# A change to a kernel

A Trainium2 kernel in Tile. Each change is traced through the code before it is run; then its result is given, and at the end why.

## The inputs

From the reference program:

~~~python
D_MODEL = 1024
BATCH = 1
SEQ = 256
DEPTH = 2
CHUNK = 64
MEM_LEN = 256
QBLOCK = 128
EPS = 1e-6
DIFF_HEADS = 4
DIFF_DK = 64
DIFF_DV = 2 * DIFF_DK
DIFF_SCALE = DIFF_DK ** -0.5
MLA_HEADS = 4
MLA_NOPE = 128
MLA_ROPE = 64
MLA_DV = 128
MLA_Q_LORA = 256
MLA_KV_LORA = 128
MLA_SCALE = (MLA_NOPE + MLA_ROPE) ** -0.5
ROPE_BASE = 10000.0
EVEN_SPLITS = (DIFF_HEADS * 2 * DIFF_DK, DIFF_HEADS * 2 * DIFF_DK, DIFF_HEADS * DIFF_DV, MLA_Q_LORA, MLA_KV_LORA, MLA_ROPE)
EVEN_IN = sum(EVEN_SPLITS)
EVEN_MIX = DIFF_HEADS * DIFF_DV + MLA_HEADS * MLA_DV
SB_HEADS = 16
SB_DH = 64
SB_WIDTH = SB_HEADS * SB_DH
SB_SCALE = SB_DH ** -0.5
XA_HEADS = 4
XA_DH = D_MODEL // XA_HEADS
D_FF = 4 * D_MODEL
N_EVEN = (DEPTH + 1) // 2
N_ODD = DEPTH // 2
kernel_name = 'chunk_causal_hybrid_diff_mla_stickbreak'
_drawn_inputs = setup_inputs
def setup_inputs(seed: int = 0) -> dict:
    key = jax.random.key(seed)
    ks = iter(jax.random.split(key, 40))
    def nrm(shape, scale):
        return jax.random.normal(next(ks), shape, jnp.float32) * scale
    def gain(shape):
        return 1.0 + nrm(shape, 0.02)
    L, E, O, D = DEPTH, N_EVEN, N_ODD, D_MODEL
    return {
        'x': nrm((BATCH, SEQ, D), 1.0),
        'mem': nrm((BATCH, MEM_LEN, D), 1.0),
        'ev_norm': gain((E, D)),
        'ev_w_in': nrm((E, D, EVEN_IN), D ** -0.5),
        'diff_lq1': nrm((E, DIFF_DK), 0.1),
        'diff_lk1': nrm((E, DIFF_DK), 0.1),
        'diff_lq2': nrm((E, DIFF_DK), 0.1),
        'diff_lk2': nrm((E, DIFF_DK), 0.1),
        'diff_subln': gain((E, DIFF_DV)),
        'mla_g_cq': gain((E, MLA_Q_LORA)),
        'mla_w_uq': nrm((E, MLA_Q_LORA, MLA_HEADS * (MLA_NOPE + MLA_ROPE)), MLA_Q_LORA ** -0.5),
        'mla_g_ckv': gain((E, MLA_KV_LORA)),
        'mla_w_ukv': nrm((E, MLA_KV_LORA, MLA_HEADS * (MLA_NOPE + MLA_DV)), MLA_KV_LORA ** -0.5),
        'ev_w_out': nrm((E, EVEN_MIX, D), EVEN_MIX ** -0.5),
        'od_norm': gain((O, D)),
        'sb_w_in': nrm((O, D, 3 * SB_WIDTH), D ** -0.5),
        'sb_w_out': nrm((O, SB_WIDTH, D), SB_WIDTH ** -0.5),
        'xa_norm': gain((L, D)),
        'xa_mem_norm': gain((L, D)),
        'xa_wq': nrm((L, D, D), D ** -0.5),
        'xa_wkv': nrm((L, D, 2 * D), D ** -0.5),
        'xa_wo': nrm((L, D, D), D ** -0.5),
        'mlp_norm': gain((L, D)),
        'mlp_w1': nrm((L, D, D_FF), D ** -0.5),
        'mlp_w2': nrm((L, D_FF, D), D_FF ** -0.5),
        'final_norm': gain((D,)),
    }
def setup_inputs(seed=0):
    import zlib
    import numpy as np
    out = dict(_drawn_inputs(seed))
    spreads = {}
    factors = {'ev_norm': 2.723,
     'diff_lk1': 3.028,
     'diff_lq2': 3.193,
     'diff_subln': 4.658,
     'mla_g_cq': 8.0,
     'mla_g_ckv': 8.0,
     'od_norm': 6.231,
     'xa_norm': 8.0,
     'xa_mem_norm': 8.0,
     'final_norm': 2.793}
    for name, (base, spread) in spreads.items():
        noise = np.random.default_rng([zlib.crc32(name.encode()), seed]).standard_normal(out[name].shape)
        drawn = base * np.exp(spread * noise) if base else spread * noise
        out[name] = __import__('jax').numpy.asarray(drawn.astype(out[name].dtype))
    for name, factor in factors.items():
        out[name] = (out[name] * factor).astype(out[name].dtype)
    return out
~~~

## The kernel

This version passes the check below.

~~~python
from contextlib import ExitStack
import numpy as np
import concourse.bass as bass
import concourse.tile as tile
from concourse import mybir
from concourse._compat import with_exitstack
F32 = mybir.dt.float32
F32R = mybir.dt.float32r
AF = mybir.ActivationFunctionType
ALU = mybir.AluOpType
AX = mybir.AxisListType
P = 128
T = 256
D = 1024
KT = D // P
EPS = 1e-6
NEG = -1.0e30
LAMBDA_INIT = 0.8 - 0.6
MLA_SCALE = 192.0 ** -0.5
C_ID, C_PERM, C_ONE = 0, 128, 256
C_COS, C_SIN = 384, 640
C_ALIBI = 896
C_MLA = 1920
C_SB = 2176
C_SCAN = 2304
C_END = 2688
G_EV, G_XA, G_MLP, G_OD, G_FIN, G_MEM = 0, (8, 32), (16, 40), 24, 48, (56, 64)
G_SUB, G_CQ, G_CKV = 72, 73, 75
G_END = 76
class Split:
    def __init__(self, kb):
        self.hi = kb.act.tile([P, KT, T], F32R, name="act_hi", tag="act")
        self.lo = kb.act.tile([P, KT, T], F32R, name="act_lo", tag="act")
class Norm(Split):
    def __init__(self, kb, gain, sums=True):
        super().__init__(kb)
        self.kb, self.gain, self.sums, self.acc = kb, gain, sums, None
    def part(self, src, kt):
        nc = self.kb.nc
        g = self.kb.gains[:, self.gain + kt:self.gain + kt + 1]
        nc.scalar.activation(out=self.hi[:, kt, :], in_=src, func=AF.Copy, scale=g)
        nc.vector.scalar_tensor_tensor(out=self.lo[:, kt, :], in0=src, scalar=g,
                                       in1=self.hi[:, kt, :].bitcast(F32),
                                       op0=ALU.mult, op1=ALU.subtract)
        if self.sums:
            self.square(src)
    def square(self, src):
        kb = self.kb
        nc = kb.nc
        sq = kb.t1("sq")
        nc.scalar.activation(out=sq, in_=src, func=AF.Square)
        if self.acc is None:
            self.acc = sq
        else:
            nc.gpsimd.tensor_tensor(out=self.acc, in0=self.acc, in1=sq, op=ALU.add)
    def finish(self, nat=True, out=None):
        return self.kb.rsqrt_mean([self.acc], D, nat=nat, out=out)
class Final:
    def __init__(self, kb):
        self.kb = kb
        self.y = kb.act.tile([P, KT, T], F32, name="y", tag="act")
        self.sqs = []
    def part(self, src, kt):
        kb = self.kb
        nc = kb.nc
        sq = kb.t1("sqf")
        nc.scalar.activation(out=sq, in_=src, func=AF.Square)
        nc.scalar.activation(out=self.y[:, kt, :], in_=src, func=AF.Copy,
                             scale=kb.gains[:, G_FIN + kt:G_FIN + kt + 1])
        if kt == 0:
            self.acc = sq
        elif kt < KT - 2:
            nc.vector.tensor_tensor(out=self.acc, in0=self.acc, in1=sq, op=ALU.add)
        else:
            if kt == KT - 2:
                self.ps = kb.ps("sm")
                nc.tensor.matmul(self.ps[:, 0:T], lhsT=kb.ones, rhs=self.acc, start=True, stop=False)
            nc.tensor.matmul(self.ps[:, 0:T], lhsT=kb.ones, rhs=sq, start=False, stop=kt == KT - 1)
class Builder:
    def __init__(self, ctx, tc, aps, out):
        self.tc, self.nc, self.aps, self.out = tc, tc.nc, aps, out
        pool = lambda name, bufs, **kw: ctx.enter_context(tc.tile_pool(name=name, bufs=bufs, **kw))
        self.const = pool("const", 1)
        self.raw = pool("raw", 4)
        self.whp = pool("whp", 4)
        self.wlp = pool("wlp", 4)
        self.act = pool("act", 10)
        self.k1 = pool("k1", 10)
        self.k2 = pool("k2", 10)
        self.k4 = pool("k4", 5)
        self.rt = pool("rt", 3)
        self.tiny = pool("tiny", 16)
        self.psum = pool("psum", 1, space=bass.MemoryType.PSUM)
        self.banks = dict(mm=3, sc=2, tr=1, po=1, sm=1)
    def t1(self, name):
        return self.k1.tile([P, T], F32, name=name, tag="k1")
    def t2(self, name, dt=F32):
        return self.k2.tile([P, 2, T], dt, name=name, tag="k2")
    def tn(self, name):
        return self.tiny.tile([P, 8], F32, name=name, tag="tiny")
    def ps(self, tag):
        return self.psum.tile([P, 512], F32, name="ps_" + tag, tag=tag, bufs=self.banks[tag])
    def ps2(self, tag):
        return self.ps(tag).rearrange("p (a b) -> p a b", a=2)
    def unit(self, name, i, width=1024):
        return self.unit_split(self.unit_load(name, i, width), 2)
    def unit_load(self, name, i, width=1024, parts=1):
        raw = self.raw.tile([P, 1024], F32, name="raw", tag="raw")[:, :width]
        w = width // parts
        for c in range(0, width, w):
            self.nc.sync.dma_start(out=raw[:, c:c + w], in_=self.aps[name][i][:, c:c + w])
        return raw
    def unit_split(self, raw, parts=1):
        nc = self.nc
        width = raw.shape[-1]
        wh = self.whp.tile([P, 1024], F32R, name="wh", tag="wh")[:, :width]
        wl = self.wlp.tile([P, 1024], F32R, name="wl", tag="wl")[:, :width]
        w = width // parts
        for c in range(0, width, w):
            s = slice(c, c + w)
            nc.scalar.copy(out=wh[:, s], in_=raw[:, s])
            nc.vector.tensor_tensor(out=wl[:, s], in0=raw[:, s], in1=wh[:, s].bitcast(F32),
                                    op=ALU.subtract)
        return wh, wl
    def passes(self, out, pairs, start=True, stop=True, **kw):
        n = len(pairs)
        for i, ((lh, ll), (rh, rl)) in enumerate(pairs):
            mm = self.nc.tensor.matmul
            mm(out, lhsT=lh, rhs=rh, start=start and i == 0, stop=False, **kw)
            mm(out, lhsT=lh, rhs=rl, start=False, stop=False, **kw)
            mm(out, lhsT=ll, rhs=rh, start=False, stop=stop and i == n - 1, **kw)
    def split_into(self, hi, lo, src):
        self.nc.scalar.copy(out=hi, in_=src)
        self.nc.vector.tensor_tensor(out=lo, in0=src, in1=hi.bitcast(F32), op=ALU.subtract)
    def rsqrt_mean(self, accs, n, w=T, nat=True, out=None):
        ps = self.ps("sm")
        for i, a in enumerate(accs):
            self.nc.tensor.matmul(ps[:, 0:w], lhsT=self.ones, rhs=a, start=i == 0,
                                  stop=i == len(accs) - 1)
        return self.rsqrt_of(ps, n, w, nat, out)
    def rsqrt_of(self, ps, n, w=T, nat=False, out=None):
        nc = self.nc
        if out is not None:
            r = out
        elif w == T:
            r = self.rt.tile([P, 258], F32, name="r", tag="rt")
        else:
            r = self.k2.tile([P, 512], F32, name="r", tag="k2")
        ms = self.k2.tile([P, 512], F32, name="ms", tag="k2")[:, :w]
        y = self.k2.tile([P, 512], F32, name="y", tag="k2")[:, :w]
        nc.scalar.activation(out=y, in_=ps[:, 0:w], func=AF.Ln, scale=1.0 / n, bias=self.eps)
        nc.vector.tensor_scalar(out=ms, in0=ps[:, 0:w], scalar1=1.0 / n, scalar2=EPS,
                                op0=ALU.mult, op1=ALU.add)
        nc.scalar.activation(out=y, in_=y, func=AF.Exp, scale=-0.5)
        nc.vector.tensor_tensor(out=ms, in0=ms, in1=y, op=ALU.mult)
        nc.vector.scalar_tensor_tensor(out=ms, in0=ms, scalar=-0.5, in1=y, op0=ALU.mult, op1=ALU.mult)
        nc.vector.scalar_tensor_tensor(out=r[:, 0:w], in0=ms, scalar=1.5, in1=y, op0=ALU.add,
                                       op1=ALU.mult)
        if nat:
            pt = self.ps("sm")
            for tt in range(2):
                nc.tensor.transpose(out=pt[:, tt * P:(tt + 1) * P], in_=r[:, tt * P:(tt + 1) * P],
                                    identity=self.ident)
            nc.vector.tensor_copy(out=r[:, T:T + 2], in_=pt[:, 0:T:P])
        return r
    def bc2(self, r):
        return r[:, None, 0:T].broadcast_to([P, 2, T])
    def proj_t(self, units, n, ps, i):
        wh, wl = units
        self.passes(ps[:, i, :], [((wh[:, kt * P:(kt + 1) * P], wl[:, kt * P:(kt + 1) * P]),
                                   (n.hi[:, kt, :], n.lo[:, kt, :])) for kt in range(KT)])
    def proj_pair(self, name, i, n):
        ps = self.ps2("mm")
        for k in range(2):
            self.proj_t(self.unit(name, i + k), n, ps, k)
        return ps
    def proj_nat(self, name, i, n):
        ps = self.ps2("mm")
        halves = [self.unit(name, i), self.unit(name, i + 1)]
        for tt in range(2):
            pairs = []
            for kt in range(KT):
                wh, wl = halves[kt // 4]
                s = slice((kt % 4) * T, (kt % 4 + 1) * T)
                ts = slice(tt * P, (tt + 1) * P)
                pairs.append(((n.hi[:, kt, ts], n.lo[:, kt, ts]), (wh[:, s], wl[:, s])))
            self.passes(ps[:, tt, :], pairs)
        return ps
    def evac_nat(self, dst, ps, r):
        for tt in range(2):
            self.nc.scalar.activation(out=dst[:, tt, :], in_=ps[:, tt, :], func=AF.Copy,
                                      scale=r[:, T + tt:T + tt + 1])
    def out_proj(self, name, o, nxt):
        for nt in range(KT):
            u = self.unit(name, nt)
            ps = self.ps2("mm")
            self.proj_t(u, o, ps, 0)
            h = self.hT[:, nt, :]
            self.nc.vector.tensor_tensor(out=h, in0=ps[:, 0, :], in1=h, op=ALU.add)
            nxt.part(h, nt)
    def mem_start(self, l):
        raws = []
        for i in range(2):
            m = self.raw.tile([P, 1024], F32, name="raw", tag="raw")
            self.nc.sync.dma_start(out=m, in_=self.aps["memT"][i])
            raws.append(m)
        n = self.mem_norm[l] = Norm(self, G_MEM[l], sums=l == 0)
        for kt in range(KT):
            n.part(raws[kt // 4][:, (kt % 4) * T:(kt % 4 + 1) * T], kt)
        if l == 0:
            self.rm = self.const.tile([P, 258], F32, name="rm")
            n.finish(out=self.rm)
        self.kT[l] = self.act.tile([P, KT, T], F32, name="kT", tag="act")
        self.vN[l] = self.act.tile([P, 2, D], F32, name="vN", tag="act")
        self.kv_todo[l] = list(range(8))
    def fill(self, l, count):
        nc = self.nc
        for _ in range(count):
            if not self.kv_todo[l]:
                return
            i = self.kv_todo[l].pop(0)
            n = self.mem_norm[l]
            if i < 4:
                ps = self.proj_pair("xkv%d" % l, 2 * i, n)
                nc.vector.tensor_tensor(out=self.kT[l][:, 2 * i:2 * i + 2, :], in0=ps,
                                        in1=self.bc2(self.rm), op=ALU.mult)
            else:
                ps = self.proj_nat("xkv%d" % l, 2 * i, n)
                c = (i - 4) * T
                self.evac_nat(self.vN[l][:, :, c:c + T], ps, self.rm)
    def transposes(self, p2):
        nc = self.nc
        pT = self.k4.tile([P, 2, 384], F32, name="pT", tag="k4")
        for hh in range(2):
            ps = self.ps("tr")
            for b in range(3):
                nc.tensor.transpose(out=ps[:, b * P:(b + 1) * P], in_=p2[:, hh, b * P:(b + 1) * P],
                                    identity=self.ident)
            nc.scalar.copy(out=pT[:, hh, :], in_=ps[:, 0:384])
        return pT
    def pv(self, out, pT, v0, v1):
        nc = self.nc
        nc.tensor.matmul(out, lhsT=v0, rhs=pT[:, 0:T], start=True, stop=False)
        nc.tensor.matmul(out[:, P:T], lhsT=v1, rhs=pT[:, T:384], start=False, stop=True)
    def softmax_rows(self, ps, tabs, scale, normalise):
        nc = self.nc
        lg = self.k4.tile([P, 2, 384], F32, name="lg", tag="k4")
        mx, nm, sums, inv = self.tn("mx"), self.tn("nm"), self.tn("sums"), self.tn("inv")
        seg = ((0, 128), (128, 384))
        for hh in range(2):
            for tt, (a, b) in enumerate(seg):
                nc.vector.tensor_tensor_reduce(out=lg[:, hh, a:b], in0=ps[hh][:, a:b],
                                               in1=tabs[hh][:, 256 - (b - a):256], scale=1.0,
                                               scalar=-3.0e38, op0=ALU.add, op1=ALU.max,
                                               accum_out=mx[:, 2 * hh + tt:2 * hh + tt + 1])
        nc.vector.tensor_scalar(out=nm[:, 0:4], in0=mx[:, 0:4], scalar1=-scale, scalar2=None,
                                op0=ALU.mult)
        for hh in range(2):
            for tt, (a, b) in enumerate(seg):
                c = 2 * hh + tt
                nc.scalar.activation(out=lg[:, hh, a:b], in_=lg[:, hh, a:b], func=AF.Exp,
                                     bias=nm[:, c:c + 1], scale=scale,
                                     accum_out=sums[:, c:c + 1])
        nc.vector.reciprocal(out=inv[:, 0:4], in_=sums[:, 0:4])
        if normalise:
            for hh in range(2):
                for tt, (a, b) in enumerate(seg):
                    c = 2 * hh + tt
                    nc.vector.tensor_scalar(out=lg[:, hh, a:b], in0=lg[:, hh, a:b],
                                            scalar1=inv[:, c:c + 1], scalar2=None, op0=ALU.mult)
        return lg, inv
    def scores(self, parts):
        ps = self.ps("sc")
        n = len(parts)
        for tt, (a, b, s) in enumerate(((0, 128, 128), (128, 384, 256))):
            for i, (q, k) in enumerate(parts):
                self.nc.tensor.matmul(ps[:, a:b], lhsT=q[:, tt * P:(tt + 1) * P], rhs=k[:, 0:s],
                                      start=i == 0, stop=i == n - 1)
        return ps
    def rope(self, dst, x, w):
        nc = self.nc
        ps = self.ps2("sm")
        nc.tensor.matmul(ps[:, 0:w, :], lhsT=self.perm, rhs=x[:, 0:w, :], start=True, stop=True)
        z = self.t2("rope_z")
        cos = self.cos[:, None, :].broadcast_to([P, w, T])
        sin = self.sin[:, None, :].broadcast_to([P, w, T])
        nc.vector.tensor_tensor(out=z[:, 0:w, :], in0=ps[:, 0:w, :], in1=sin, op=ALU.mult)
        nc.vector.tensor_tensor(out=x[:, 0:w, :], in0=x[:, 0:w, :], in1=cos, op=ALU.mult)
        for rows in dst:
            rs = slice(*rows[0])
            nc.vector.tensor_tensor(out=rows[1], in0=x[rs, 0:w, :], in1=z[rs, 0:w, :], op=ALU.add)
    def mixer0(self, n, nxt, first):
        nc = self.nc
        r = n.finish()
        ps_cq = self.ps2("mm")
        for i in range(2):
            self.proj_t(first[i], n, ps_cq, i)
        ps_kv = self.proj_pair("w_in0", 2, n)
        cq = self.t2("cq")
        nc.vector.tensor_tensor(out=cq, in0=ps_cq, in1=self.bc2(r), op=ALU.mult)
        ckr = self.t2("ckr")
        nc.vector.tensor_tensor(out=ckr, in0=ps_kv, in1=self.bc2(r), op=ALU.mult)
        def latent(x, w, gain):
            hi, lo = self.t2("lat_hi", F32R), self.t2("lat_lo", F32R)
            sq = self.t2("lat_sq")
            nc.scalar.activation(out=sq[:, 0:w, :], in_=x[:, 0:w, :], func=AF.Square)
            for i in range(w):
                g = self.gains[:, gain + i:gain + i + 1]
                nc.scalar.activation(out=hi[:, i, :], in_=x[:, i, :], func=AF.Copy, scale=g)
                nc.vector.scalar_tensor_tensor(out=lo[:, i, :], in0=x[:, i, :], scalar=g,
                                               in1=hi[:, i, :].bitcast(F32),
                                               op0=ALU.mult, op1=ALU.subtract)
            return hi, lo, self.rsqrt_mean([sq[:, i, :] for i in range(w)], P * w, nat=w == 1)
        ch, cl, r_ckv = latent(ckr, 1, G_CKV)
        qh, ql, r_cq = latent(cq, 2, G_CQ)
        def diff_proj(pr):
            ps = self.proj_nat("w_in0", 4 + 6 * pr, n)
            av = self.t2("av")
            self.evac_nat(av, ps, r)
            ps = self.proj_pair("w_in0", 6 + 6 * pr, n)
            q = self.t2("dq")
            nc.vector.scalar_tensor_tensor(out=q, in0=ps, scalar=0.125, in1=self.bc2(r),
                                           op0=ALU.mult, op1=ALU.mult)
            ps = self.proj_pair("w_in0", 8 + 6 * pr, n)
            k = self.t2("dk")
            nc.vector.tensor_tensor(out=k, in0=ps, in1=self.bc2(r), op=ALU.mult)
            return q, k, av
        d0 = diff_proj(0)
        self.late_constants()
        uh, ul = self.unit("w_ukv", 0)
        qk = self.act.tile([P, KT, T], F32, name="mla_qk", tag="act")
        qn, kn = qk[:, 0:4, :], qk[:, 4:8, :]
        qv = self.act.tile([P, KT, T], F32, name="mla_qv", tag="act")
        qr, vb = qv[:, 0:4, :], qv[:, 4:8, :].rearrange("p (a b) c -> p a (b c)", a=2)
        for pr in range(2):
            ps = self.ps2("mm")
            for i in range(2):
                s = slice((2 * pr + i) * P, (2 * pr + i + 1) * P)
                self.passes(ps[:, i, :], [((uh[:, s], ul[:, s]), (ch[:, 0, :], cl[:, 0, :]))])
            nc.vector.tensor_tensor(out=kn[:, 2 * pr:2 * pr + 2, :], in0=ps, in1=self.bc2(r_ckv),
                                    op=ALU.mult)
        for tt in range(2):
            ps = self.ps("mm")
            ts = slice(tt * P, (tt + 1) * P)
            self.passes(ps, [((ch[:, 0, ts], cl[:, 0, ts]), (uh[:, 512:1024], ul[:, 512:1024]))])
            nc.scalar.activation(out=vb[:, tt, :], in_=ps, func=AF.Copy,
                                 scale=r_ckv[:, T + tt:T + tt + 1])
        uh, ul = self.unit("w_uqn", 0)
        for pr in range(2):
            ps = self.ps2("mm")
            for i in range(2):
                pairs = []
                for k in range(2):
                    s = slice(k * 512 + (2 * pr + i) * P, k * 512 + (2 * pr + i + 1) * P)
                    pairs.append(((uh[:, s], ul[:, s]), (qh[:, k, :], ql[:, k, :])))
                self.passes(ps[:, i, :], pairs)
            nc.vector.tensor_tensor(out=qn[:, 2 * pr:2 * pr + 2, :], in0=ps, in1=self.bc2(r_cq),
                                    op=ALU.mult)
        uh, ul = self.unit("w_uqr", 0, 512)
        ps = self.ps2("mm")
        for i in range(2):
            pairs = []
            for k in range(2):
                s = slice(k * 256 + i * P, k * 256 + (i + 1) * P)
                pairs.append(((uh[:, s], ul[:, s]), (qh[:, k, :], ql[:, k, :])))
            self.passes(ps[:, i, :], pairs)
        qx = self.t2("qx")
        nc.vector.tensor_tensor(out=qx, in0=ps, in1=self.bc2(r_cq), op=ALU.mult)
        nc.gpsimd.memset(qr, 0.0)
        self.rope([((0, 64), qr[0:64, 0::2, :]), ((64, 128), qr[64:128, 1::2, :])], qx, 2)
        kr = self.t1("kr")
        self.rope([((0, 128), kr[:, None, :])], ckr[:, 1:2, :], 1)
        d1 = diff_proj(1)
        self.mem_start(0)
        o_all = Split(self)
        oh, ol = o_all.hi, o_all.lo
        def mla_pair(pr):
            ps = [self.scores([(qn[:, h, :], kn[:, h, :]), (qr[:, h, :], kr)])
                  for h in (2 * pr, 2 * pr + 1)]
            p2, _ = self.softmax_rows(ps, (self.mla_mask, self.mla_mask), MLA_SCALE, True)
            pT = self.transposes(p2)
            po = self.ps2("po")
            for hh in range(2):
                c = slice((2 * pr + hh) * P, (2 * pr + hh + 1) * P)
                self.pv(po[:, hh, :], pT[:, hh, :], vb[:, 0, c], vb[:, 1, c])
            k = 4 + 2 * pr
            self.split_into(oh[:, k:k + 2, :], ol[:, k:k + 2, :], po)
        def diff_pair(pr, q, k, av):
            pd = self.k4.tile([P, 2, 384], F32, name="pd", tag="k4")
            for hd in range(2):
                h = 2 * pr + hd
                ps = [self.scores([(q[rs, hd, :], k[rs, hd, :])])
                      for rs in (slice(0, 64), slice(64, 128))]
                tab = self.alibi[:, h * T:(h + 1) * T]
                e, inv = self.softmax_rows(ps, (tab, tab), 1.0, False)
                c2 = self.tn("c2")
                nc.vector.tensor_scalar(out=c2[:, 0:2], in0=inv[:, 2:4], scalar1=self.neglam,
                                        scalar2=None, op0=ALU.mult)
                for tt, (a, b) in enumerate(((0, 128), (128, 384))):
                    nc.vector.tensor_scalar(out=e[:, 1, a:b], in0=e[:, 1, a:b],
                                            scalar1=c2[:, tt:tt + 1], scalar2=None, op0=ALU.mult)
                    nc.vector.scalar_tensor_tensor(out=pd[:, hd, a:b], in0=e[:, 0, a:b],
                                                   scalar=inv[:, tt:tt + 1], in1=e[:, 1, a:b],
                                                   op0=ALU.mult, op1=ALU.add)
            pT = self.transposes(pd)
            po = self.ps2("po")
            for hd in range(2):
                c = slice(hd * P, (hd + 1) * P)
                self.pv(po[:, hd, :], pT[:, hd, :], av[:, 0, c], av[:, 1, c])
            o = self.t2("do")
            nc.scalar.copy(out=o, in_=po)
            sq = self.t2("dsq")
            nc.scalar.activation(out=sq, in_=po, func=AF.Square)
            rs = self.rsqrt_mean([sq.rearrange("p a b -> p (a b)")], P, w=512, nat=False)
            nc.vector.scalar_tensor_tensor(out=o, in0=o, scalar=self.gsub,
                                           in1=rs.rearrange("p (a b) -> p a b", a=2),
                                           op0=ALU.mult, op1=ALU.mult)
            self.split_into(oh[:, 2 * pr:2 * pr + 2, :], ol[:, 2 * pr:2 * pr + 2, :], o)
        diff_pair(0, *d0)
        mla_pair(0)
        diff_pair(1, *d1)
        mla_pair(1)
        self.fill(0, 8)
        self.out_proj("w_out0", o_all, nxt)
    def mixer1(self, n, nxt):
        nc = self.nc
        o = Split(self)
        r = None
        for g in range(4):
            if r is None:
                r = n.finish()
            ps = self.proj_pair("w_in1", 6 * g, n)
            q = self.t2("sq_q")
            nc.vector.tensor_tensor(out=q, in0=ps, in1=self.bc2(r), op=ALU.mult)
            ps = self.proj_pair("w_in1", 6 * g + 2, n)
            k = self.t2("sq_k")
            nc.vector.tensor_tensor(out=k, in0=ps, in1=self.bc2(r), op=ALU.mult)
            ps = self.proj_nat("w_in1", 6 * g + 4, n)
            v = self.t2("sq_v")
            self.evac_nat(v, ps, r)
            for pp in range(2):
                ps = [self.ps("sc") for _ in range(2)]
                for tt, (a, b, s) in enumerate(((0, 128, 128), (128, 384, 256))):
                    for hh in range(2):
                        rs = slice(64 * hh, 64 * hh + 64)
                        nc.tensor.matmul(ps[hh][:, a:b], lhsT=q[rs, pp, tt * P:(tt + 1) * P],
                                         rhs=k[rs, pp, 0:s], start=True, stop=True)
                beta = self.k4.tile([P, 2, 384], F32, name="beta", tag="k4")
                keep = self.k4.tile([P, 2, 384], F32, name="keep", tag="k4")
                sfx = self.k4.tile([P, 2, 384], F32, name="sfx", tag="k4")
                for hh in range(2):
                    z, bt, kp, c = ps[hh][:, 0:384], beta[:, hh, :], keep[:, hh, :], sfx[:, hh, :]
                    diag = z.rearrange("p (b c) -> p b c", b=3)[:, 0::2, :]
                    nc.vector.tensor_tensor(out=diag, in0=diag, op=ALU.add,
                                            in1=self.sb_mask[:, None, :].broadcast_to([P, 2, P]))
                    nc.scalar.activation(out=kp, in_=z, func=AF.Sigmoid, scale=-0.125)
                    nc.scalar.activation(out=bt, in_=z, func=AF.Sigmoid, scale=0.125)
                    nc.vector.tensor_tensor_scan(out=c[:, ::-1], data0=kp[:, ::-1], data1=self.scan1,
                                                 initial=1.0, op0=ALU.mult, op1=ALU.add)
                    for a, b in ((0, 127), (128, 383)):
                        nc.vector.tensor_tensor(out=bt[:, a:b], in0=bt[:, a:b], in1=c[:, a + 1:b + 1],
                                                op=ALU.mult)
                        nc.gpsimd.memset(bt[:, b:b + 1], 0.0)
                pT = self.transposes(beta)
                po = self.ps("po")[:, 0:T]
                for blk, (a, b, t0) in enumerate(((0, 256, 0), (256, 384, 128))):
                    for hh in range(2):
                        rs = slice(64 * hh, 64 * hh + 64)
                        cs = slice((2 * pp + hh) * 64, (2 * pp + hh) * 64 + 64)
                        nc.tensor.matmul(po[rs, t0:T], lhsT=v[:, blk, cs], rhs=pT[:, hh, a:b],
                                         start=blk == 0, stop=blk == 1)
                kt = 2 * g + pp
                self.split_into(o.hi[:, kt, :], o.lo[:, kt, :], po)
        self.tc.keep_in_program_order(
            nc.scalar.preload_act_table_set("natural_log_exp_and_others"))
        self.fill(1, 2)
        self.out_proj("w_out1", o, nxt)
    def cross(self, l, n, nxt):
        nc = self.nc
        o = Split(self)
        kT, vN = self.kT[l], self.vN[l]
        sc = self.tn("sc")
        r = n.finish()
        nc.vector.tensor_scalar(out=sc[:, 0:2], in0=r[:, T:T + 2], scalar1=1.0 / 16.0, scalar2=None,
                                op0=ALU.mult)
        for pr in range(2):
            ps = []
            for hh in range(2):
                h = 2 * pr + hh
                pq = self.proj_pair("wq%d" % l, 2 * h, n)
                q = self.t2("xq")
                nc.scalar.copy(out=q, in_=pq)
                z = self.ps2("sc")
                for tt in range(2):
                    for i in range(2):
                        nc.tensor.matmul(z[:, tt, :], lhsT=q[:, i, tt * P:(tt + 1) * P],
                                         rhs=kT[:, 2 * h + i, :], start=i == 0, stop=i == 1)
                ps.append(z)
            self.fill(1, 2 if l == 0 else 1)
            pT = self.k4.tile([P, 2, 2, T], F32, name="xpT", tag="k4")
            for hh in range(2):
                z = ps[hh]
                nm, sums, inv = self.tn("nm"), self.tn("sums"), self.tn("inv")
                nc.vector.tensor_reduce(out=nm[:, 0:2], in_=z, axis=AX.X, op=ALU.max, negate=True)
                nc.vector.tensor_tensor(out=nm[:, 0:2], in0=nm[:, 0:2], in1=sc[:, 0:2], op=ALU.mult)
                e = self.t2("xe")
                for tt in range(2):
                    nc.scalar.activation(out=e[:, tt, :], in_=z[:, tt, :], func=AF.Exp,
                                         bias=nm[:, tt:tt + 1], scale=sc[:, tt:tt + 1],
                                         accum_out=sums[:, tt:tt + 1])
                nc.vector.reciprocal(out=inv[:, 0:2], in_=sums[:, 0:2])
                for tt in range(2):
                    nc.vector.tensor_scalar(out=e[:, tt, :], in0=e[:, tt, :],
                                            scalar1=inv[:, tt:tt + 1], scalar2=None, op0=ALU.mult)
                pst = self.ps2("tr")
                for mb in range(2):
                    for tt in range(2):
                        nc.tensor.transpose(out=pst[:, mb, tt * P:(tt + 1) * P],
                                            in_=e[:, tt, mb * P:(mb + 1) * P], identity=self.ident)
                nc.scalar.copy(out=pT[:, hh], in_=pst)
            for hh in range(2):
                h = 2 * pr + hh
                po = self.ps2("po")
                for i in range(2):
                    c = slice(h * T + i * P, h * T + (i + 1) * P)
                    for mb in range(2):
                        nc.tensor.matmul(po[:, i, :], lhsT=vN[:, mb, c], rhs=pT[:, hh, mb, :],
                                         start=mb == 0, stop=mb == 1)
                self.split_into(o.hi[:, 2 * h:2 * h + 2, :], o.lo[:, 2 * h:2 * h + 2, :], po)
        self.out_proj("wo%d" % l, o, nxt)
    def mlp(self, l, n, nxt):
        nc = self.nc
        accs = None
        fs = []
        TAIL = 2
        def w2_part(j, u, nts):
            wh, wl = u
            fh, fl = fs[j // 2]
            i = j % 2
            for nt in nts:
                s = slice(nt * P, (nt + 1) * P)
                out = accs[nt // 2][:, nt % 2, :]
                self.passes(out, [((wh[:, s], wl[:, s]), (fh[:, i, :], fl[:, i, :]))],
                            start=j == 0 and nt % 2 == 0, stop=j == 31, skip_group_check=True)
        r = None
        tail = []
        for j in range(17):
            if j < 16:
                if r is None:
                    r = n.finish(nat=False)
                ps = self.proj_pair("w1_%d" % l, 2 * j, n)
                m = self.t2("m")
                nc.vector.scalar_tensor_tensor(out=m, in0=ps, scalar=0.0, in1=self.bc2(r),
                                               op0=ALU.max, op1=ALU.mult)
                fh, fl = self.t2("fh", F32R), self.t2("fl", F32R)
                nc.scalar.activation(out=fh, in_=m, func=AF.Square)
                nc.vector.tensor_tensor(out=m, in0=m, in1=m, op=ALU.mult)
                nc.vector.tensor_tensor(out=fl, in0=m, in1=fh.bitcast(F32), op=ALU.subtract)
                fs.append((fh, fl))
            if j == 0:
                continue
            if accs is None:
                accs = [self.ps2(tag) for tag in ("sc", "sc", "tr", "po")]
            for k in (2 * j - 2, 2 * j - 1):
                u = self.unit("w2_%d" % l, k)
                if k < 32 - TAIL:
                    w2_part(k, u, range(8))
                else:
                    tail.append((k, u))
        for pr in range(4):
            for k, u in tail:
                w2_part(k, u, (2 * pr, 2 * pr + 1))
            for i in range(2):
                h = self.hT[:, 2 * pr + i, :]
                nc.vector.tensor_tensor(out=h, in0=accs[pr][:, i, :], in1=h,
                                        op=ALU.add)
                nxt.part(h, 2 * pr + i)
    def late_constants(self):
        nc = self.nc
        self.load_c(C_COS, C_END)
        lqk = self.const.tile([P, 4, 64], F32, name="lqk")
        nc.sync.dma_start(out=lqk, in_=self.aps["lam"])
        lam = self.const.tile([P, 4], F32, name="lam")
        prod = self.t1("prod")[:, 0:P].rearrange("p (a b) -> p a b", a=2)
        nc.vector.tensor_tensor(out=prod, in0=lqk[:, 0::2, :], in1=lqk[:, 1::2, :], op=ALU.mult)
        nc.vector.tensor_reduce(out=lam[:, 0:2], in_=prod, axis=AX.X, op=ALU.add)
        nc.scalar.activation(out=lam[:, 0:2], in_=lam[:, 0:2], func=AF.Exp)
        nc.vector.tensor_tensor(out=lam[:, 2:3], in0=lam[:, 0:1], in1=lam[:, 1:2], op=ALU.subtract)
        nc.vector.tensor_scalar(out=lam[:, 2:3], in0=lam[:, 2:3], scalar1=LAMBDA_INIT, scalar2=-1.0,
                                op0=ALU.add, op1=ALU.mult)
        self.neglam = lam[:, 2:3]
        gsub = self.const.tile([P, 1], F32, name="gsub")
        nc.vector.tensor_scalar(out=gsub, in0=self.gains[:, G_SUB:G_SUB + 1],
                                scalar1=1.0 - LAMBDA_INIT, scalar2=None, op0=ALU.mult)
        self.gsub = gsub
    def build(self):
        nc = self.nc
        self.kT, self.vN, self.kv_todo, self.mem_norm = {}, {}, {}, {}
        self.hT = self.const.tile([P, KT, T], F32, name="hT")
        self.gains = self.const.tile([P, G_END], F32, name="gains")
        nc.scalar.preload_act_table_set("natural_log_exp_and_others")
        self.eps = self.const.tile([P, 1], F32, name="eps")
        nc.vector.memset(self.eps, EPS)
        nc.sync.dma_start(out=self.gains, in_=self.aps["gains"])
        load_x = lambda i: nc.sync.dma_start(out=self.hT[:, 2 * i:2 * i + 2, :], in_=self.aps["xT"][i])
        cst = self.const.tile([P, C_END], F32, name="cst")
        load_c = lambda a, b: nc.sync.dma_start(out=cst[:, a:b], in_=self.aps["cst"][:, a:b])
        col = lambda a, w: cst[:, a:a + w]
        self.ident, self.perm, self.ones = col(C_ID, P), col(C_PERM, P), col(C_ONE, P)
        self.cos, self.sin = col(C_COS, T), col(C_SIN, T)
        self.alibi, self.mla_mask = col(C_ALIBI, 4 * T), col(C_MLA, T)
        self.sb_mask, self.scan1 = col(C_SB, P), col(C_SCAN, 384)
        load_x(0)
        w0 = self.unit_load("w_in0", 0, 1024, 2)
        load_x(1)
        load_x(2)
        load_x(3)
        w1 = self.unit_load("w_in0", 1)
        self.load_c = load_c
        load_c(0, C_COS)
        n = Norm(self, G_EV, sums=False)
        first = []
        for kt in range(KT):
            h = self.hT[:, kt, :]
            n.part(h, kt)
            sq = self.t1("sq")
            nc.gpsimd.tensor_tensor(out=sq, in0=h, in1=h, op=ALU.mult)
            if kt == 0:
                n.acc = sq
            else:
                nc.gpsimd.tensor_tensor(out=n.acc, in0=n.acc, in1=sq, op=ALU.add)
            if kt == 1:
                first.append(self.unit_split(w0, 2))
        first.append(self.unit_split(w1))
        xa = Norm(self, G_XA[0])
        self.mixer0(n, xa, first)
        self.mem_start(1)
        ml = Norm(self, G_MLP[0])
        self.cross(0, xa, ml)
        od = Norm(self, G_OD)
        self.mlp(0, ml, od)
        xa = Norm(self, G_XA[1])
        self.mixer1(od, xa)
        ml = Norm(self, G_MLP[1])
        self.cross(1, xa, ml)
        fin = Final(self)
        self.mlp(1, ml, fin)
        r = self.rsqrt_of(fin.ps, D)
        ov = self.out.rearrange("(k p) t -> p k t", p=P)
        rb = r[:, None, 0:T].broadcast_to([P, 2, T])
        for i, (eng, dma) in enumerate(((nc.vector, nc.sync), (nc.vector, nc.scalar),
                                        (nc.vector, nc.sync), (nc.gpsimd, nc.scalar))):
            y = fin.y[:, 2 * i:2 * i + 2, :]
            eng.tensor_tensor(out=y, in0=y, in1=rb, op=ALU.mult)
            dma.dma_start(out=ov[:, 2 * i:2 * i + 2, :], in_=y)
@with_exitstack
def trunk_kernel(ctx: ExitStack, tc: tile.TileContext, aps, out):
    Builder(ctx, tc, aps, out).build()
def _kt_by_cols(w, cols):
    k, n = w.shape
    a = w.reshape(k // P, P, n // cols, cols).transpose(2, 1, 0, 3)
    return np.ascontiguousarray(a).reshape(n // cols, P, (k // P) * cols)
def _t_units(w):
    return _kt_by_cols(w, P)
def _nat_units(w):
    n = w.shape[1]
    a = w.reshape(2, 4, P, n // T, T).transpose(3, 0, 2, 1, 4)
    return np.ascontiguousarray(a).reshape(n // T * 2, P, 1024)
def _row_units(w):
    return np.ascontiguousarray(w).reshape(w.shape[0] // P, P, w.shape[1])
def _constants():
    c = np.zeros((P, C_END), np.float32)
    i = np.arange(P)
    c[i, C_ID + i] = 1.0
    swap = (i // 64) * 64 + (i % 64 + 32) % 64
    c[swap, C_PERM + i] = 1.0
    c[:, C_ONE:C_ONE + P] = 1.0
    inv = np.float32(10000.0) ** (-np.arange(32, dtype=np.float32) / np.float32(32))
    ang = np.arange(T, dtype=np.float32)[None, :] * inv[:, None]
    cos, sin = np.cos(ang), np.sin(ang)
    c[:, C_COS:C_COS + T] = np.concatenate([cos, cos, cos, cos], 0)
    c[:, C_SIN:C_SIN + T] = np.concatenate([-sin, sin, -sin, sin], 0)
    t = np.arange(P, 2 * P)[:, None]
    s = np.arange(T)[None, :]
    hidden = (s // 64) > (t // 64)
    for h in range(4):
        slope = np.float32(2.0 ** (-2.0 * (h + 1)))
        c[:, C_ALIBI + h * T:C_ALIBI + (h + 1) * T] = np.where(
            hidden, np.float32(NEG), -slope * np.abs(t - s).astype(np.float32))
    c[:, C_MLA:C_MLA + T] = np.where(hidden, np.float32(NEG), np.float32(0))
    d = np.arange(P)
    sb = np.where(d[None, :] >= d[:, None], np.float32(NEG), np.float32(0))
    sb[:, P - 1] = -NEG
    c[:, C_SB:C_SB + P] = sb
    last = np.zeros(384, np.float32)
    last[[127, 383]] = 1.0
    c[:, C_SCAN:C_SCAN + 384] = last[::-1]
    return c
def _layout(x, mem, ev_norm, ev_w_in, diff_lq1, diff_lk1, diff_lq2, diff_lk2, diff_subln, mla_g_cq,
            mla_w_uq, mla_g_ckv, mla_w_ukv, ev_w_out, od_norm, sb_w_in, sb_w_out, xa_norm,
            xa_mem_norm, xa_wq, xa_wkv, xa_wo, mlp_norm, mlp_w1, mlp_w2, final_norm):
    a = {}
    a["xT"] = np.ascontiguousarray(
        x[0].T.reshape(4, 2, P, T).transpose(0, 2, 1, 3)).reshape(4, P, 2, T)
    a["memT"] = np.ascontiguousarray(
        mem[0].T.reshape(2, 4, P, T).transpose(0, 2, 1, 3)).reshape(2, P, 1024)
    cols = [ev_norm[0], xa_norm[0], mlp_norm[0], od_norm[0], xa_norm[1], mlp_norm[1], final_norm,
            xa_mem_norm[0], xa_mem_norm[1], diff_subln[0], mla_g_cq[0], mla_g_ckv[0]]
    a["gains"] = np.ascontiguousarray(np.concatenate([c.reshape(-1, P) for c in cols], 0).T)
    a["cst"] = _constants()
    a["lam"] = np.ascontiguousarray(np.broadcast_to(
        np.stack([diff_lq1[0], diff_lk1[0], diff_lq2[0], diff_lk2[0]])[None], (P, 4, 64)))
    w = ev_w_in[0]
    aq, ak, av = w[:, 0:512], w[:, 512:1024], w[:, 1024:1536]
    cq, ckv, kr = w[:, 1536:1792], w[:, 1792:1920], w[:, 1920:1984]
    parts = [_t_units(cq), _t_units(ckv), _t_units(np.concatenate([kr, kr], 1))]
    for pr in range(2):
        s = slice(pr * T, (pr + 1) * T)
        parts += [_nat_units(av[:, s]), _t_units(aq[:, s]), _t_units(ak[:, s])]
    a["w_in0"] = np.concatenate(parts, 0)
    uq = mla_w_uq[0].reshape(256, 4, 192)
    a["w_uqn"] = _kt_by_cols(uq[:, :, :128].reshape(256, 512), 512)
    a["w_uqr"] = _kt_by_cols(uq[:, :, 128:].reshape(256, 256), 256)
    ukv = mla_w_ukv[0].reshape(P, 4, 256)
    a["w_ukv"] = np.concatenate([ukv[:, :, :128].reshape(P, 512),
                                 ukv[:, :, 128:].reshape(P, 512)], 1)[None]
    a["w_out0"] = _t_units(ev_w_out[0])
    w = sb_w_in[0]
    parts = []
    for g in range(4):
        s = slice(g * T, (g + 1) * T)
        parts += [_t_units(w[:, 0:1024][:, s]), _t_units(w[:, 1024:2048][:, s]),
                  _nat_units(w[:, 2048:3072][:, s])]
    a["w_in1"] = np.concatenate(parts, 0)
    a["w_out1"] = _t_units(sb_w_out[0])
    for l in range(2):
        a["wq%d" % l] = _t_units(xa_wq[l])
        a["xkv%d" % l] = np.concatenate([_t_units(xa_wkv[l][:, :D]), _nat_units(xa_wkv[l][:, D:])], 0)
        a["wo%d" % l] = _t_units(xa_wo[l])
        a["w1_%d" % l] = _t_units(mlp_w1[l])
        a["w2_%d" % l] = _row_units(mlp_w2[l])
    return {k: np.ascontiguousarray(v) for k, v in a.items()}
def kernel(**inputs):
    import concourse.bacc as bacc
    from concourse.bass_utils import run_bass_kernel_spmd
    host = _layout(**{k: np.asarray(v) for k, v in inputs.items()})
    nc = bacc.Bacc("TRN2", target_bir_lowering=False, num_devices=1)
    arrays, aps = {}, {}
    for name, a in host.items():
        arrays["in_" + name] = a
        aps[name] = nc.dram_tensor("in_" + name, a.shape, mybir.dt.from_np(a.dtype),
                                   kind="ExternalInput").ap()
    out = nc.dram_tensor("out_T", (D, T), F32, kind="ExternalOutput").ap()
    with tile.TileContext(nc, schedule_with_timeline_sim=True) as tc:
        trunk_kernel(tc, aps, out)
    r = run_bass_kernel_spmd(nc, [arrays], core_ids=[0])
    return np.ascontiguousarray(r.results[0]["out_T"].T)[None]
~~~

## The check

Each version is built for the chip and then run in the instruction-level simulator with its race detector on. The run must end, and the outputs must be finite and agree with the reference within bounds. A version can fail by a data race, a semaphore race, a deadlock, NaN or inf, wrong values, a read of memory that it has not written, or a refusal by the build. The simulator fills memory that was never written with NaN and refuses most reads of bytes that still belong to an earlier tile. Tile gives a tile its slot at its first write; tiles of one tag take their slots in the order in which the code first writes them, while other ready work may be reordered; a deadlock over slots is found when the kernel is built.

## Change 1, to the kernel above

~~~diff
--- before.py
+++ after.py
@@ -65,8 +65,9 @@
         nc = kb.nc
         sq = kb.t1("sqf")
         nc.scalar.activation(out=sq, in_=src, func=AF.Square)
-        nc.scalar.activation(out=self.y[:, kt, :], in_=src, func=AF.Copy,
-                             scale=kb.gains[:, G_FIN + kt:G_FIN + kt + 1])
+        nc.gpsimd.tensor_scalar(out=self.y[:, kt, :], in0=src,
+                                scalar1=kb.gains[:, G_FIN + kt:G_FIN + kt + 1], scalar2=0.0,
+                                op0=ALU.mult, op1=ALU.add)
         if kt == 0:
             self.acc = sq
         elif kt < KT - 2:
@@ -85,9 +86,9 @@
         self.whp = pool("whp", 4)
         self.wlp = pool("wlp", 4)
         self.act = pool("act", 10)
-        self.k1 = pool("k1", 10)
+        self.k1 = pool("k1", 6)
         self.k2 = pool("k2", 10)
-        self.k4 = pool("k4", 5)
+        self.k4 = pool("k4", 6)
         self.rt = pool("rt", 3)
         self.tiny = pool("tiny", 16)
         self.psum = pool("psum", 1, space=bass.MemoryType.PSUM)
@@ -132,6 +133,10 @@
     def split_into(self, hi, lo, src):
         self.nc.scalar.copy(out=hi, in_=src)
         self.nc.vector.tensor_tensor(out=lo, in0=src, in1=hi.bitcast(F32), op=ALU.subtract)
+    def split2(self, name, src):
+        hl = self.k4.tile([P, 4, T], F32R, name=name, tag="k4")
+        self.split_into(hl[:, 0:2, :], hl[:, 2:4, :], src)
+        return hl[:, 0:2, :], hl[:, 2:4, :]
     def rsqrt_mean(self, accs, n, w=T, nat=True, out=None):
         ps = self.ps("sm")
         for i, a in enumerate(accs):
@@ -484,20 +489,22 @@
         nc.vector.tensor_scalar(out=sc[:, 0:2], in0=r[:, T:T + 2], scalar1=1.0 / 16.0, scalar2=None,
                                 op0=ALU.mult)
         for pr in range(2):
-            ps = []
+            ps, vs = [], []
             for hh in range(2):
                 h = 2 * pr + hh
+                kh, kl = self.split2("xk", kT[:, 2 * h:2 * h + 2, :])
+                vs.append(self.split2("xv", vN[:, :, h * T:(h + 1) * T]))
                 pq = self.proj_pair("wq%d" % l, 2 * h, n)
-                q = self.t2("xq")
-                nc.scalar.copy(out=q, in_=pq)
+                qh, ql = self.t2("xqh", F32R), self.t2("xql", F32R)
+                self.split_into(qh, ql, pq)
                 z = self.ps2("sc")
                 for tt in range(2):
-                    for i in range(2):
-                        nc.tensor.matmul(z[:, tt, :], lhsT=q[:, i, tt * P:(tt + 1) * P],
-                                         rhs=kT[:, 2 * h + i, :], start=i == 0, stop=i == 1)
+                    ts = slice(tt * P, (tt + 1) * P)
+                    self.passes(z[:, tt, :], [((qh[:, i, ts], ql[:, i, ts]), (kh[:, i, :], kl[:, i, :]))
+                                              for i in range(2)])
                 ps.append(z)
-            self.fill(1, 2 if l == 0 else 1)
-            pT = self.k4.tile([P, 2, 2, T], F32, name="xpT", tag="k4")
+            if l == 0 or pr == 0:
+                self.fill(1, 2)
             for hh in range(2):
                 z = ps[hh]
                 nm, sums, inv = self.tn("nm"), self.tn("sums"), self.tn("inv")
@@ -517,15 +524,14 @@
                     for tt in range(2):
                         nc.tensor.transpose(out=pst[:, mb, tt * P:(tt + 1) * P],
                                             in_=e[:, tt, mb * P:(mb + 1) * P], identity=self.ident)
-                nc.scalar.copy(out=pT[:, hh], in_=pst)
-            for hh in range(2):
                 h = 2 * pr + hh
+                vh, vl = vs[hh]
+                ph, pl = self.split2("xp", pst)
                 po = self.ps2("po")
                 for i in range(2):
-                    c = slice(h * T + i * P, h * T + (i + 1) * P)
-                    for mb in range(2):
-                        nc.tensor.matmul(po[:, i, :], lhsT=vN[:, mb, c], rhs=pT[:, hh, mb, :],
-                                         start=mb == 0, stop=mb == 1)
+                    c = slice(i * P, (i + 1) * P)
+                    self.passes(po[:, i, :], [((vh[:, mb, c], vl[:, mb, c]), (ph[:, mb, :], pl[:, mb, :]))
+                                              for mb in range(2)])
                 self.split_into(o.hi[:, 2 * h:2 * h + 2, :], o.lo[:, 2 * h:2 * h + 2, :], po)
         self.out_proj("wo%d" % l, o, nxt)
     def mlp(self, l, n, nxt):
~~~

### Trace

1. The diff, hunk by hunk.
- `Final.part`: the write of `self.y[:, kt, :]` (tag `act`) moves from ScalarE to GpSimd `tensor_scalar`.
- Pools: `k1` goes from 10 to 6 slots, `k4` from 5 to 6.
- New `split2`: one `k4` tile `[P, 4, T]` F32R, halves 0:2 and 2:4.
- `cross`, scores: splits of `kT` (`xk`), `vN` (`xv`) and q (`xqh`, `xql`, tag `k2`). The `sc` bank is filled through `passes`.
- `cross`, fill: `fill(1, 2 if l == 0 else 1)` becomes `if l == 0 or pr == 0: self.fill(1, 2)`.
- `cross`, output: `xpT` is replaced by `xp` split from the `tr` bank. The po loop joins the softmax loop.

2. GpSimd op. `src` is `h = self.hT[:, 2 * pr + i, :]` from `mlp`, an SBUF tile, not `accs`. `y` and `gains` are SBUF too. The Trainium skill's PSUM page bars GpSimd from PSUM, and no operand lies there. `scalar1` is a `[P, 1]` F32 pointer and `scalar2` the immediate 0.0; x*g+0 equals the former scaled copy. The readers of `y` are the final `eng.tensor_tensor` calls, three on VectorE and one on GpSimd, and after them the stores. Tile orders all of them on the tile, so kt 0 to 7 are each written before the multiply. No fault here.

3. Space, in bytes per partition. const: hT 8192, gains 320, eps 32, cst 10752, rm 1056, lqk 1024, lam 32, gsub 32, giving 21440. raw, whp and wlp take 3*16384 = 49152. act takes 81920. k1 is 6*1024 = 6144. k2 is 20480. k4 is 6*4096 = 24576, since `[P,4,T]` is 4*256*4 = 4096, as large as the old `xpT`. rt is 3*1056 = 3168, tiny 512. The sum is 207392 against about 212992 (208 KiB, SBUF page). k1 gives up 4096 and k4 gains 4096, so the total equals the former one.

4. Do six `k1` slots suffice? In `Norm.square` the first `sq` stays as `acc` and each later one dies after its add. At `mem_start(0)` the holders are `kr` (until the MLA scores), the memory `acc`, and one transient `sq`: three, plus overlap. `n.acc` of the first norm died at `finish`, and `prod` dies in `late_constants`. In `out_proj("w_out0")` the holders are `xa.acc` and transients; `mem_start(1)` has `sums=False`. In `Final`, kt 0 gives acc, kt 1 to 5 are added and freed, and kt 6 and 7 are freed by the matmuls. No point holds six tiles whose release lies later in program order.

5. `k4` in `cross`, l=0, pr=0. First writes in order: xk0, xv0, xk1, xv1, xp0, xp1. That is slots 0 to 5, exactly six. xk0 is released by the z0 matmuls, xk1 by the z1 matmuls, xv0 and xp0 by the first po, xv1 and xp1 by the second. At pr=1, xk0 needs one slot, already released by pr=0's z0; xv0 takes another, such as xk1's; the third and fourth can take xv0's and xp0's. Every release depends only on instructions written earlier, none needing a later `k4` tile. Could the list `vs` hold more than two? It is reset each pr. `mixer1` needs beta, keep, sfx and pT: four, under six. No cycle of slots results.

6. `k2` in `cross`. Two `finish` scratch tiles, then xqh/xql twice, then xe twice: six before pr 1, of ten. xqh and xql are freed by z's matmuls; xe by its transposes. This closes.

7. Are the `vN` columns written before the moved, earlier read? For l=0, `mixer0` runs `fill(0, 8)`, so items 0 to 7 all exist. For l=1 the list begins with 8 items: `cross(0)` pops 2 at each pr, 0 to 3 (all of `kT[1]`); `mixer1` pops 4 and 5, columns 0:512, heads 0 and 1. In `cross(1)`, pr=0 splits heads 0 and 1, `vN` columns 0:256 and 256:512: written. Its `fill(1, 2)` then pops 6 and 7, columns 512:1024. At pr=1 the splits read heads 2 and 3, columns 512:768 and 768:1024: written one pr earlier. With the old schedule, item 7 would have come after the read at pr=1; the changed condition is what covers it. No unwritten read remains.

8. Order around `act`. `mem_norm[1]` is last read by item 7, now at pr=0 and so earlier than before. Holders in `cross(1)`: xa 2, o 2, kT, vN, mem_norm 2, and ml 2 from `out_proj`: ten of ten, with mem_norm dead by then. This closes.

9. Indices and shapes. `kT[:, 2h:2h+2, :]` is `[P,2,256]`; `kh[:, i, :]` equals the old `kT[:, 2h+i, :]`. `vN[:, :, h*T:(h+1)*T]` is `[P,2,256]`, and `c = i*P..` inside it equals the old `h*T + i*P`. `ph[:, mb, :]` is the old `pT[:, hh, mb, :]`. In the second hh loop `h = 2 * pr + hh` is set anew before `o.hi` uses it, and `vs[hh]` matches. `passes` with two pairs gives six matmuls: start on the first, stop on the sixth; all operands are F32R on both sides.

10. PSUM groups. z[:,0,:] closes before z[:,1,:] starts in the same 2 KiB bank. The second start clears bits of the whole bank but not the data (PSUM page), and the first half receives no further matmul. The same holds for po i=0 and i=1. `tr` and `po` have one bank each: pst0 is read by ScalarE and VectorE in `split_into`, and po0 likewise, before hh=1 rewrites them. Tile orders these same-bank accesses. `sc` has two banks, z0 and z1, each freed by its own exp before pr=1 writes. Closed.

11. `split2` writes hi by `scalar.copy` and lo by `vector.tensor_tensor` with `hi.bitcast(F32)`. The slot opens with the hi write; lo depends on hi. For `pst`, VectorE has one PSUM input and one SBUF input, within the PSUM page's limit of one. All start at partition 0. The matmuls read only halves that both engines have completed.

12. Values. The dropped term is lo*lo, as in every projection feeding these scores, so the error class is the one already present upstream. The logits are large because of the gains of 8, but q and k already pass through this three-term product. The printed lines show no magnification beyond that.

13. Weighing: no fault was followed to an end. The riskiest new access is the early split of `vN` heads 2 and 3 in `cross(1)`, closed by `if l == 0 or pr == 0: self.fill(1, 2)`; next is the six-slot `k4` ring, closed by releases that all lie earlier in program order. The forecast is that the version runs and agrees.

Verdict before the run: it passes the check (chance of passing: 90 in 100).

### Result

The version passed the check.

## Why change 1 passed

A near version read memory that it had not written, or went out of bounds:

~~~text
RuntimeError: Attempt to read data for sbuf tensor vN_2060 (id: 266) accessed memory that's potentially conflicting with
  - act_hi_2063 (line 32, id: 269)
~~~

From that version to this one:

~~~diff
--- before.py
+++ after.py
@@ -504,5 +504,6 @@
                                               for i in range(2)])
                 ps.append(z)
-            self.fill(1, 2 if l == 0 else 1)
+            if l == 0 or pr == 0:
+                self.fill(1, 2)
             for hh in range(2):
                 z = ps[hh]
~~~

The place most easily broken is `vs.append(self.split2("xv", vN[:, :, h * T:(h + 1) * T]))`. It reads `vN` ahead of the `fill` in the same `pr`, where the kernel before the change read it after.

For `l == 1`, eight items queue up. `cross(0)` pops 0 to 3 and `mixer1` pops 4 and 5, so `vN` columns 0:512 exist on entry. At pr=0 heads 0 and 1 need just those. At pr=1 heads 2 and 3 need 512:1024, written by items 6 and 7. `if l == 0 or pr == 0:` with `self.fill(1, 2)` emits both at pr=0.

The near version's `self.fill(1, 2 if l == 0 else 1)` popped only item 6 at pr=0. Item 7, columns 768:1024, came after head 3's split had read them. Tile had no earlier writer to order that read behind. The message names `vN_2060` against `act_hi_2063`, another tile of tag `act`; it names neither instruction nor columns, so head 3 is likely. `vN[1]` takes its slot at its first write, in `mixer1`, so the bytes likely still counted as an earlier `cross` output's.

The old kernel was protected because its `vN` matmuls followed the pr=1 `fill`. The deciding rule, program order of write before read, comes from the code; the refusal comes from the message.

On a chip. No chip run of this version is shown, and a pass in the simulator leaves that open.

The trace in hindsight. The forecast was right. Step 7 decided it: it counted the queue and saw that item 7 would have followed the read under the old `fill`, which the near version's message bears out. One count is false. Step 6 says "six before pr 1, of ten", but the tiles it lists are two scratch, four `xqh`/`xql` and two `xe`: eight, still under ten. Step 12 had no numeric bound for the three-term products and partly guessed; the pass settles values for this check's inputs only. The pass also settles the doubts on slots in steps 4 to 6 and 8 as far as the build goes.

To carry over. When a change moves a read ahead of a queue-driven `fill`, count the items popped before that read for each layer and trip, and match them to the columns read.
